# A change to a kernel

A Trainium2 kernel in Tile. Each change is traced through the code before it is run; then its result is given, and at the end why.

## The inputs

From the reference program:

~~~python
D_MODEL = 1024
BATCH = 1
SEQ = 1024
DEPTH = 1
MEM_LEN = 256
EPS = 1e-6
GLA_HEADS = 4
GLA_DK = 64
GLA_DV = 128
GLA_RANK = 16
GLA_TAU = 16.0
GLA_CHUNK = 64
SWA_HEADS = 8
SWA_KV_HEADS = 2
SWA_DH = 64
WINDOW = 128
REL_BUCKETS = 32
REL_MAX_DIST = 128
CROSS_HEADS = 4
CROSS_DH = D_MODEL // CROSS_HEADS
D_FF = 2816
CONV_WIDTH = 3
GLA_KW = GLA_HEADS * GLA_DK
GLA_VW = GLA_HEADS * GLA_DV
SWA_QW = SWA_HEADS * SWA_DH
SWA_KVW = SWA_KV_HEADS * SWA_DH
D_MIX = GLA_VW + SWA_QW
IN_SPLITS = (GLA_KW, GLA_KW, GLA_VW, GLA_VW, GLA_RANK, SWA_QW, SWA_KVW, SWA_KVW)
D_IN = 2320
kernel_name = "hybrid_gla_swa_parallel_heads"
_drawn_inputs = setup_inputs
def setup_inputs(seed: int = 0) -> dict:
    key = jax.random.key(seed)
    ks = jax.random.split(key, 24)
    f32 = jnp.float32
    def nrm(k, shape, scale):
        return jax.random.normal(k, shape, f32) * scale
    def gain(k, shape):
        return 1.0 + 0.02 * jax.random.normal(k, shape, f32)
    return {
        "x": nrm(ks[0], (BATCH, SEQ, D_MODEL), 1.0),
        "mem": nrm(ks[1], (BATCH, MEM_LEN, D_MODEL), 1.0),
        "norm_mix": gain(ks[2], (DEPTH, D_MODEL)),
        "w_in": nrm(ks[3], (DEPTH, D_MODEL, D_IN), D_MODEL ** -0.5),
        "w_alpha": nrm(ks[4], (DEPTH, GLA_RANK, GLA_KW), GLA_RANK ** -0.5),
        "b_alpha": nrm(ks[5], (DEPTH, GLA_KW), 0.1),
        "gla_gain": gain(ks[6], (DEPTH, GLA_DV)),
        "rel_bias": nrm(ks[7], (REL_BUCKETS, SWA_HEADS), 0.5),
        "sinks": nrm(ks[8], (DEPTH, SWA_HEADS), 0.5),
        "w_out": nrm(ks[9], (DEPTH, D_MIX, D_MODEL), D_MIX ** -0.5),
        "norm_cross": gain(ks[10], (DEPTH, D_MODEL)),
        "norm_mem": gain(ks[11], (DEPTH, D_MODEL)),
        "w_q_c": nrm(ks[12], (DEPTH, D_MODEL, D_MODEL), D_MODEL ** -0.5),
        "w_k_c": nrm(ks[13], (DEPTH, D_MODEL, D_MODEL), D_MODEL ** -0.5),
        "w_v_c": nrm(ks[14], (DEPTH, D_MODEL, D_MODEL), D_MODEL ** -0.5),
        "w_o_c": nrm(ks[15], (DEPTH, D_MODEL, D_MODEL), D_MODEL ** -0.5),
        "norm_ffn": gain(ks[16], (DEPTH, D_MODEL)),
        "w_up": nrm(ks[17], (DEPTH, D_MODEL, 2 * D_FF), D_MODEL ** -0.5),
        "conv_w": nrm(ks[18], (DEPTH, CONV_WIDTH, 2 * D_FF), CONV_WIDTH ** -0.5),
        "conv_b": nrm(ks[19], (DEPTH, 2 * D_FF), 0.01),
        "w_down": nrm(ks[20], (DEPTH, D_FF, D_MODEL), D_FF ** -0.5),
        "norm_final": gain(ks[21], (D_MODEL,)),
    }
def setup_inputs(seed=0):
    import zlib
    import numpy as np
    out = dict(_drawn_inputs(seed))
    spreads = {}
    factors = {'norm_mix': 3.032,
     'b_alpha': 2.792,
     'gla_gain': 6.208,
     'sinks': 28.939,
     'norm_cross': 8.0,
     'norm_mem': 8.0,
     'norm_ffn': 12.017,
     'conv_b': 24.029,
     'norm_final': 7.523}
    for name, (base, spread) in spreads.items():
        noise = np.random.default_rng([zlib.crc32(name.encode()), seed]).standard_normal(out[name].shape)
        drawn = base * np.exp(spread * noise) if base else spread * noise
        out[name] = __import__('jax').numpy.asarray(drawn.astype(out[name].dtype))
    for name, factor in factors.items():
        out[name] = (out[name] * factor).astype(out[name].dtype)
    return out
~~~

## The kernel

This version passes the check below. Parts that the changes do not touch are left out, as marked.

~~~python
import itertools
import math
from contextlib import ExitStack, contextmanager
import numpy as np
import concourse.bass as bass
import concourse.tile as tile
from concourse import mybir
from concourse.masks import make_identity
F32 = mybir.dt.float32
F32R = mybir.dt.float32r
BF16 = mybir.dt.bfloat16
I32 = mybir.dt.int32
AF = mybir.ActivationFunctionType
ALU = mybir.AluOpType
PSUM = bass.MemoryType.PSUM
DRAM = bass.MemoryType.DRAM
P = 128
T = 1024
D = 1024
NT = T // P
NK = D // P
MEM = 256
# ... lines 23 to 26 left out
NREL = 383
NW = 6
NPLAIN = 2
AHEAD = 2
# ... lines 31 to 44 left out
class Layer:
# ... lines 46 to 62 left out
    def stage(self, shape=(P, NK, P)):
        return self.wnew("st", shape, F32, 3)
# ... lines 65 to 73 left out
    def bank(self, role):
        return self.psum.tile([P, 512], F32, name=self.name("ps" + role), tag=role, bufs=self.roles[role])
    def split(self, src, hi, lo, gain=None):
        nc = self.nc
        if gain is None:
            h = nc.scalar.copy(out=hi, in_=src)
            l = nc.vector.tensor_tensor(out=lo, in0=src, in1=hi.bitcast(F32), op=ALU.subtract)
        else:
            h = nc.scalar.mul(out=hi, in_=src, mul=gain)
            l = nc.vector.scalar_tensor_tensor(out=lo, in0=src, scalar=gain, in1=hi.bitcast(F32),
                                               op0=ALU.mult, op1=ALU.subtract)
        return h, l
    def load(self, pieces, shape=(P, NK, P), alloc=None, parts=1, gains=None):
        st = self.fetch(pieces, shape)
        if gains is not None:
            self.nc.vector.tensor_tensor(out=st, in0=st, in1=gains.unsqueeze(2).to_broadcast(list(shape)),
                                         op=ALU.mult)
# ... lines 91 to 93 left out
        for c in range(0, shape[1], n):
            self.split(st[:, c:c + n], hi[:, c:c + n], lo[:, c:c + n])
        return hi, lo
    def fetch(self, pieces, shape=(P, NK, P)):
        st = self.stage(shape)
        for dst, src in pieces:
            self.fetched = self.nc.sync.dma_start(out=dst(st), in_=src)
        return st
    @staticmethod
    def columns(w, c0):
        return [(lambda t: t, w.rearrange("(kt p) c -> p kt c", p=P)[:, :, c0:c0 + P])]
    def load_cols(self, w, c0, gains=None):
        return self.load(self.columns(w, c0), gains=gains)
    def mm3(self, out, lh, ll, rh, rl, start, stop):
        mm = self.nc.tensor.matmul
        mm(out, lhsT=lh, rhs=rh, start=start, stop=False)
        mm(out, lhsT=lh, rhs=rl, start=False, stop=False)
        mm(out, lhsT=ll, rhs=rh, start=False, stop=stop)
    def proj_t(self, w, act, evac, order=range(NK), role="F"):
        hi, lo = w
        order = list(order)
        for h in range(2):
# ... lines 116 to 119 left out
            evac(slice(512 * h, 512 * h + 512), ps)
# ... lines 121 to 127 left out
    def rsqrt_steps(self, dst, ssq, n, width):
# ... lines 129 to 132 left out
        def guess():
            nc.vector.tensor_scalar(out=v, in0=ssq, scalar1=1.0 / n, scalar2=EPS, op0=ALU.mult, op1=ALU.add)
            nc.scalar.activation(out=t, in_=v, func=AF.Ln)
            nc.scalar.activation(out=y, in_=t, func=AF.Exp, scale=-0.5)
        def newton():
            nc.vector.tensor_tensor(out=t, in0=y, in1=y, op=ALU.mult)
            nc.vector.tensor_tensor(out=t, in0=t, in1=v, op=ALU.mult)
            nc.vector.tensor_scalar(out=t, in0=t, scalar1=-0.5, scalar2=1.5, op0=ALU.mult, op1=ALU.add)
            nc.vector.tensor_tensor(out=dst, in0=y, in1=t, op=ALU.mult)
        return guess, newton
    def sumsq(self, src, acc, n):
        junk = self.const.tile([P, T], BF16, name=self.name("junk"), tag="junk", bufs=1)
        self.nc.scalar.activation(out=junk[:, :n], in_=src, func=AF.Square, accum_out=acc)
    def broadcast_rows(self, cols, bc, halves=(0, 1), role="O"):
        nc = self.nc
        for h in halves:
            ps = self.bank(role)
            for i in range(4):
                nc.tensor.matmul(ps[:, i * P:(i + 1) * P], rhs=self.ident, start=True, stop=True,
                                 lhsT=cols[:, 4 * h + i:4 * h + i + 1].to_broadcast([P, P]))
            nc.scalar.copy(out=bc[:, 512 * h:512 * h + 512], in_=ps)
    def rstd_half(self, r, sq, half):
        ps = self.bank("O")
        for i in range(4 * half, 4 * half + 4):
            self.nc.tensor.matmul(ps[:, i:i + 1], lhsT=sq[:, i * P:(i + 1) * P], rhs=self.ones[:, 0:1],
                                  start=True, stop=True)
        sl = slice(4 * half, 4 * half + 4)
# ... lines 160 to 169 left out
    def act_set(self, s, after):
        with self.tc.issue_after(after.ins):
            self.nc.scalar.preload_act_table_set(s)
    def constants(self):
# ... lines 174 to 179 left out
        rows = [("norm_mix", a["norm_mix"], 8), ("norm_mem", a["norm_mem"], 8), ("norm_cross", a["norm_cross"], 8),
                ("norm_ffn", a["norm_ffn"], 8), ("gla_gain", a["gla_gain"], 1), ("conv_b", a["conv_b"], 44),
# ... lines 182 to 185 left out
        self.vec_at = 0
    def vectors(self, group, new, queue):
        nc, base = self.nc, self.vec_at
        v = new("vrows", [P, P], bufs=2)
        at = 0
        for nm, src, n in group:
            queue.dma_start(out=v[at:at + n, :], in_=src.rearrange("o (n p) -> (o n) p", p=P))
            self.col[nm] = base + at
            at += n
        ps = self.bank("O")
        nc.tensor.transpose(ps[:, :at], v[:at, :], self.ident[:at, :at])
        nc.vector.tensor_copy(out=self.vec[:, base:base + at], in_=ps[:, :at])
# ... lines 198 to 209 stand in the diff
        return self.vec[:, c:c + n]
    def v(self, nm, i=0):
        c = self.col[nm] + i
        return self.vec[:, c:c + 1]
    def swa_bias(self, new):
        nc, a = self.nc, self.a
        oh = new("prob", [BUCKETS + 1, NREL], bufs=4)
        nc.sync.dma_start(out=oh, in_=a["onehot"])
        rel = self.small("rel", [BUCKETS + 1, 8], bufs=1)
        nc.vector.memset(rel[BUCKETS:BUCKETS + 1], NEG)
        nc.sync.dma_start(out=rel[:BUCKETS], in_=a["rel_bias"])
        ps = self.bank("O")
# ... lines 222 to 227 left out
        for g in range(2):
            hs = slice(4 * g, 4 * g + 4)
            nc.sync.dma_start(out=skew[hs].rearrange("h (q i) -> h q i", i=NREL),
                              in_=line[hs].unsqueeze(1).to_broadcast([4, P, NREL]))
        src = skew[:, 127:127 + P * (NREL - 1)].rearrange("h (q i) -> q h i", i=NREL - 1)
        self.bias = [new("bias", [P, 4, 256], bufs=2) for _ in range(2)]
        for g in range(2):
            nc.sync.dma_start(out=self.bias[g], in_=src[:, 4 * g:4 * g + 4, 0:256])
# ... lines 236 to 245 left out
        nc.vector.tensor_scalar(out=self.nsink, in0=self.sink, scalar1=-1.0, scalar2=None, op0=ALU.mult)
# ... lines 247 to 263 left out
        parts = [[new("wg", [P, 3, MEM], F32R, 8) for _ in range(2)] for _ in range(3)]
# ... lines 265 to 275 left out
    def memory_parts(self, new):
# ... lines 277 to 281 left out
        weights, banks, keys = {}, [], []
        def room():
            return new("la", [P, 2, 512], F32R, 2)
        def save(t, src, ds, part):
            def high():
                nc.scalar.copy(out=t[:, 0], in_=src)
            def low():
                nc.vector.tensor_tensor(out=t[:, 1], in0=src, in1=t[:, 0].bitcast(F32), op=ALU.subtract)
                for q, d in enumerate(ds):
                    dst = d.rearrange("p (s x m) -> p s x m", s=2, x=2)[:, :, part]
                    nc.gpsimd.dma_start(out=dst, in_=t[:, :, q * MEM:(q + 1) * MEM].bitcast(F32))
            return high, low
        def prepare(n):
            if n < 8:
                c, k = 2 * (n // 4), 2 * (n % 4)
                shape, pieces = (P, 2, 512), [(lambda t: t, wv[:, k:k + 2, 256 * c:256 * c + 512])]
            else:
                shape, pieces = (P, NK, P), self.columns(a["w_k_c"][0], (n - 8) * P)
            st = self.fetch(pieces, shape)
            def high():
# ... lines 302 to 308 stand in the diff
            if n < 8:
                c, k = 2 * (n // 4), 2 * (n % 4)
                if k == 0:
                    banks[:] = [self.bank("O") for _ in range(2)]
                for i in range(2):
                    tk = slice(i * P, (i + 1) * P)
                    for q in range(2):
                        self.mm3(banks[i], mh[k + q][:, tk], ml[k + q][:, tk], wh[:, q], wl[:, q], k + q == 0,
                                 k + q == NK - 1)
                if k < NK - 2:
                    return []
                (h0, l0), (h1, l1) = (save(room(), banks[i], (v_d[c], v_d[c + 1]), i) for i in range(2))
# ... lines 321 to 334 left out
    def load_row(self, i, keep, new):
        t = keep("gr", (P, T), bufs=4) if i < 4 else new("prob", (P, T), bufs=4)
        self.nc.sync.dma_start(out=t, in_=self.a["x"][0, i * P:(i + 1) * P, :])
        return t
    def save_x(self, new):
        self.xt_d = self.dram.tile([NK, P, T], F32, name="xt_d")
        for k, (hi, lo) in enumerate(self.x):
            for h in range(2):
                sl = slice(512 * h, 512 * h + 512)
# ... lines 344 to 346 left out
    def row_weights(self, cols, ks=range(NK), alloc=None):
# ... lines 348 to 351 left out
        for g in range(ks.start, ks.stop, step):
            m = min(step, ks.stop - g)
            pieces, at = [], 0
            for c0, c in cols:
                pieces.append((lambda t, at=at, c=c: t[:, :, at:at + c], w[:, g:g + m, c0:c0 + c]))
                at += c
# ... lines 358 to 361 left out
    def row_tile(self, i, weights, evac, role="F"):
        n, hs, ls = weights
        ps = self.bank(role)
        tk = slice(i * P, (i + 1) * P)
        for k, (xh, xl) in enumerate(self.x):
            self.mm3(ps[:, :n], xh[:, tk], xl[:, tk], hs[k], ls[k], k == 0, k == NK - 1)
        evac(i, ps)
    def rows_a(self, keep, new):
        nc = self.nc
        self.ga = keep("ga", [P, NT, 16])
        self.sv = new("sv", [P, NT, P])
        self.gva = keep("gva", [P, NT, P])
        def evac(i, ps):
            r = self.rstd[:, i:i + 1]
            nc.scalar.mul(out=self.ga[:, i], in_=ps[:, 0:16], mul=r)
            for d, c in ((self.sv, 16), (self.gva, 144)):
                nc.vector.tensor_scalar(out=d[:, i], in0=ps[:, c:c + P], scalar1=r, scalar2=None, op0=ALU.mult)
# ... lines 379 to 381 left out
        def load_weights(k0, k1):
            st, at = self.stage((P, k1 - k0, n)), 0
            for c0, c in cols:
                nc.sync.dma_start(out=st[:, :, at:at + c], in_=w[:, k0:k1, c0:c0 + c])
                at += c
            return st
        hs, ls = [None] * NK, [None] * NK
        def split_weights(st, k0, k1):
            hi, lo = (self.wslot("w", (P, k1 - k0, n)) for _ in range(2))
            for k in range(k0, k1):
                hs[k], ls[k] = hi[:, k - k0], lo[:, k - k0]
                self.split(st[:, k - k0], hs[k], ls[k], self.v("norm_mix", k))
        xr = [self.load_row(0, keep, new)]
        st = [load_weights(0, 3), load_weights(3, 6)]
        xr.append(self.load_row(1, keep, new))
        st.append(load_weights(6, 8))
        xr += [self.load_row(i, keep, new) for i in range(2, NT)]
# ... lines 399 to 404 left out
        def transposed(i, k):
            tk = slice(i * P, (i + 1) * P)
            ps = self.bank("S").rearrange("p (k t) -> p k t", k=4)
            for q in range(4):
                nc.tensor.transpose(ps[:, q], xr[i][:, (k + q) * P:(k + q + 1) * P], self.ident)
            self.split(ps, xh[:, k:k + 4, tk], xl[:, k:k + 4, tk])
# ... lines 411 to 414 left out
        def products(ps, i, ks):
            tk = slice(i * P, (i + 1) * P)
            for k in ks:
                self.mm3(ps[:, :n], xh[:, k, tk], xl[:, k, tk], hs[k], ls[k], k == 0, k == NK - 1)
        e = mybir.EngineType
        with self.tc.manual_schedule(engines={e.PE, e.DVE, e.Activation}):
            transposed(0, 0)
            split_weights(st[0], 0, 3)
            transposed(0, 4)
            for i in range(NT):
                ps = self.bank("FO"[i % 2])
                cuts = (0, 3, 6, NK) if i == 0 else (0, NK)
                for k0, k1 in zip(cuts, cuts[1:]):
                    if i == 0 and k0:
                        split_weights(st[k0 // 3], k0, k1)
# ... lines 430 to 440 left out
    def rows_b(self, new, weights, between):
        n, hs, ls = weights
        self.gvb = [new("gvb", [P, 2, 384], bufs=4) for _ in range(NT // 2)]
        def part(ps, i, ks):
            tk = slice(i * P, (i + 1) * P)
            for k in ks:
                xh, xl = self.x[k]
                self.mm3(ps[:, :n], xh[:, tk], xl[:, tk], hs[k], ls[k], k == 0, k == NK - 1)
        def evac(i, ps):
            self.nc.vector.tensor_scalar(out=self.gvb[i // 2][:, i % 2], in0=ps[:, :n],
                                         scalar1=self.rstd[:, i:i + 1], scalar2=None, op0=ALU.mult)
# ... lines 452 to 457 left out
        for i in range(3, NT):
            b = self.bank("F")
            part(b, i, range(NK))
            evac(i, b)
            next(between, None)
    def gla_v(self, i, h):
        return self.gva[:, i] if h == 0 else self.gvb[i // 2][:, i % 2, P * (h - 1):P * h]
    def gate_silu(self, after):
        with self.tc.issue_after(after.ins):
            for t in self.gr:
                last = self.nc.scalar.activation(out=t, in_=t, func=AF.Silu)
        self.act_set(EXP_LN, last)
    def cols_in(self, t, w, scale):
        for _ in self.cols_parts(t, w, scale):
            pass
        return t
    def cols_parts(self, t, w, scale):
        hi, lo = w
        for h in range(2):
            sl = slice(512 * h, 512 * h + 512)
            ps = self.bank("F")
# ... lines 479 to 481 left out
            self.nc.vector.scalar_tensor_tensor(out=t[:, sl], in0=ps, scalar=scale, in1=self.rstd_bc[:, sl],
                                                op0=ALU.mult, op1=ALU.mult)
            yield
    def cols_gla(self, keep):
        w = self.a["w_in"][0]
        self.gk, self.gq, self.gr = [], [], []
        first = [self.load_cols(w, 256, self.mix_gains(0, NK))]
        def parts():
            for tiles, tag, c0, n, scale in ((self.gk, "gk", 256, 2, 1.0), (self.gq, "gq", 0, 2, 0.125),
                                             (self.gr, "gr", 1024, 4, 1.0)):
                for t in range(n):
                    dst = keep(tag, bufs=n)
                    tiles.append(dst)
                    weights = first.pop(0) if first else None
                    if weights is None and tiles is self.gk:
                        with self.tc.issue_after(self.masked.ins):
                            weights = self.load_cols(w, c0 + P * t, self.mix_gains(0, NK))
                    elif weights is None:
                        weights = self.load_cols(w, c0 + P * t, self.mix_gains(0, NK))
                    yield from self.cols_parts(dst, weights, scale)
# ... lines 502 to 511 left out
    def gla_gates(self, keep, new):
# ... lines 513 to 520 left out
        nc.vector.tensor_tensor(out=wal[64:96], in0=wf[64:96], in1=wal[64:96].bitcast(F32), op=ALU.subtract)
# ... lines 522 to 526 left out
        nc.vector.tensor_tensor(out=gs[:, :, 32:48], in0=self.ga, in1=gs[:, :, 0:16].bitcast(F32), op=ALU.subtract)
        at = new("prob", [96, T], F32R, 4)
        halves = [slice(0, 512), slice(512, 1024)]
        for h in range(2):
            ps = self.bank("S")
            for i in range(4):
                nc.tensor.transpose(ps[:96, i * P:(i + 1) * P], gs[:, 4 * h + i].bitcast(F32), self.ident)
            nc.vector.tensor_copy(out=at[:, halves[h]], in_=ps[:96])
        self.la = [keep("gr", bufs=4) for _ in range(2)]
        self.b = [keep("gr", bufs=4) for _ in range(2)]
# ... lines 537 to 539 left out
        for t in range(2):
            e = new("prob", [P, T], bufs=4)
            for sl in halves:
                ps = self.bank("S")
                nc.tensor.matmul(ps, lhsT=wal[:, t * P:(t + 1) * P], rhs=at[:, sl], start=True, stop=True)
# ... lines 545 to 547 left out
                nc.vector.scalar_tensor_tensor(out=self.la[t][:, sl], in0=ps, scalar=0.0, in1=e[:, sl], op0=ALU.min,
                                               op1=ALU.subtract)
            nc.vector.tensor_tensor_scan(out=self.b[t], data0=run, data1=self.la[t], initial=0.0, op0=ALU.mult,
# ... lines 551 to 554 left out
    def gla_decay_keys(self, keep):
        nc = self.nc
        self.ke = keep("ke", [P, 4, 2, 256])
        for t in range(2):
            b, d = self.chunks(self.b[t]), self.la[t]
            nc.vector.tensor_tensor(out=self.chunks(d), in0=b[:, :, 63:64].to_broadcast([P, 16, 64]), in1=b,
                                    op=ALU.subtract)
            nc.scalar.activation(out=d, in_=d, func=AF.Exp, scale=1.0 / 16)
            nc.vector.tensor_tensor(out=d, in0=d, in1=self.gk[t], op=ALU.mult)
            en = self.ke[:, 2 * t:2 * t + 2].rearrange("p g i c -> p (g i c)")
            nc.scalar.activation(out=en, in_=self.b[t], func=AF.Exp, scale=-1.0 / 16)
            nc.vector.tensor_tensor(out=self.gk[t], in0=self.gk[t], in1=en, op=ALU.mult)
# ... lines 567 to 574 left out
    def gla_decay_queries(self, keep):
        nc = self.nc
        self.dec = keep("dec", [P, 2, 16])
        for t in range(2):
# ... lines 579 to 581 left out
            nc.vector.tensor_tensor(out=self.gq[t], in0=self.gq[t], in1=eb, op=ALU.mult)
    def swa_fill(self, keep):
        columns = self.cols_gla(keep)
        def parts():
            for n in range(16):
                if n == 4:
                    self.gla_decay_keys(keep)
                elif n in (6, 7):
                    for g in (2 * n - 12, 2 * n - 11):
                        self.gla_key_rows(g)
                elif n == 8:
                    self.gla_decay_queries(keep)
                next(columns)
                yield
        return parts()
    def gla(self, new, prepare, multiply):
        nc = self.nc
        mixes = self.swa_mix()
        high, low, out = {}, {}, {}
        def weights(*parts):
            for n in parts:
                high[n], low[n] = prepare(n)
                if 6 <= n < 14:
                    with self.tc.issue_after(self.fetched.ins):
                        next(mixes)
        def splits(*parts):
# ... lines 608 to 614 stand in the diff
        def read(n):
            for f in out[n]:
# ... lines 617 to 634 stand in the diff
            states = self.gla_states(2, states[4], sums, new, newton)
# ... lines 636 to 643 stand in the diff
            parts(4, 5)
            weights(6)
            r, newton = self.gla_norm(po, new, high[6])
            states = self.gla_states(4, states[4], sums, new, newton)
            o = self.gla_scaled(po, r, new)
            low[6]()
# ... lines 650 to 659 stand in the diff
            weights(10)
            r, newton = self.gla_norm(po, new, high[10])
            states = self.gla_states(6, states[4], sums, new, newton)
            o = self.gla_scaled(po, r, new)
            low[10]()
            self.gla_mask(pa)
            read(8)
            read(9)
# ... lines 668 to 680 stand in the diff
            read(12)
            r, newton = self.gla_norm(po, new, high[15])
            low[15]()
            newton()
            read(13)
            o = self.gla_scaled(po, r, new)
            parts(15)
            read(14)
            read(15)
            gated = self.gla_gated(6, o, new)
            self.gla_split(6, gated)
        for u in range(2):
            for h in range(2):
# ... lines 694 to 696 left out
    def gla_state_sums(self, i):
        ps = [self.bank("S").rearrange("p (q t v) -> p q t v", q=2, t=2) for _ in range(2)]
        for q in range(2):
            for t in range(2):
                for c, p in ((0, 0), (1, 1), (0, 1), (1, 0)):
                    h = 2 * t + p
                    self.nc.tensor.matmul(ps[c][64 * p:64 * p + 64, q, t],
                                          lhsT=self.ke[64 * c:64 * c + 64, i // 2, q, 64 * h:64 * h + 64],
                                          rhs=self.gla_v(i + q, h)[64 * c:64 * c + 64], start=True, stop=True)
        return ps
    def gla_states(self, i, state, ps, new, between=None):
        nc = self.nc
        states = [state]
        for n in range(4):
            if n == 2 and between:
                between()
            nxt = new("S", [P, 2, P], bufs=5)
            for t in range(2):
                nc.vector.scalar_tensor_tensor(out=nxt[:, t], in0=state[:, t],
                                               scalar=self.dec[:, t, 2 * i + n:2 * i + n + 1],
                                               in1=ps[n % 2][:, n // 2, t], op0=ALU.mult, op1=ALU.add)
            state = nxt
            states.append(nxt)
# ... lines 720 to 755 stand in the diff
        for p in range(2):
            sq = new("lse", [P, 512], bufs=2).rearrange("p (n v) -> p n v", n=4)
            nc.scalar.activation(out=sq, in_=po[p], func=AF.Square)
            nc.vector.tensor_reduce(out=ssq[:, 4 * p:4 * p + 4], in_=sq, axis=mybir.AxisListType.X, op=ALU.add)
        if after:
            after()
        r = self.small("grs", [P, 8])
        guess, newton = self.rsqrt_steps(r, ssq, P, 8)
        guess()
        return r, newton
    def gla_scaled(self, po, r, new):
        o = [new("o", [P, 4, P], bufs=2) for _ in range(2)]
        for n in range(4):
            for p in range(2):
                self.scaled = self.nc.scalar.mul(out=o[p][:, n], in_=po[p][:, n], mul=r[:, 4 * p + n:4 * p + n + 1])
        return o
    def gla_gated(self, i, o, new):
        nc = self.nc
        tk = slice(i * P, (i + 2) * P)
        gated = []
        for u in range(2):
            pt = self.bank("S").rearrange("p (t q) -> p t q", t=2)
            for t in range(2):
# ... lines 779 to 787 stand in the diff
        sl = slice((i % 4) * P, (i % 4 + 2) * P)
        for u in range(2):
            hi, lo = self.og[u][i // 4]
            self.split(gated[u], hi[:, :, sl], lo[:, :, sl])
    def swa(self, new, fill):
        nc = self.nc
        self.ow_d = self.dram.tile([2, 2, 2, P, T], F32, name="ow_d")
        with self.tc.manual_schedule(engines={mybir.EngineType.PE}):
            probs, last = self.swa_softmax(0, new)
            for b in range(NT):
                done = probs
                if b < NT - 1:
                    probs, last = self.swa_softmax(b + 1, new)
                next(fill)
                pts = self.swa_transposed(b, done, new)
                next(fill)
                self.swa_values(b, pts, new)
        return last
# ... lines 806 to 809 left out
    def swa_softmax(self, b, new):
        nc = self.nc
        q = slice(b * P, (b + 1) * P)
        k0, nk = self.swa_keys(b)
        off = 256 - nk
        ps = [[self.bank("S").rearrange("p (t k) -> p t k", t=2) for _ in range(2)] for _ in range(2)]
        for u in range(2):
            for t in range(2):
                for g in range(2):
                    pr = slice(64 * g, 64 * g + 64)
                    nc.tensor.matmul(ps[u][g][:, t, :nk], lhsT=self.sq[2 * u + t][pr, q], rhs=self.sk[pr, k0:k0 + nk],
                                     start=True, stop=True)
        probs = []
        for u in range(2):
# ... lines 824 to 834 left out
            us = slice(4 * u, 4 * u + 4)
            nc.vector.scalar_tensor_tensor(out=nm, in0=mx, scalar=-1.0, in1=self.nsink[:, us], op0=ALU.mult,
                                           op1=ALU.min)
            den = self.small("den", [P, 4])
            for n in range(4):
                last = nc.scalar.activation(out=prob[:, n, :nk], in_=prob[:, n, :nk], func=AF.Exp,
# ... lines 841 to 843 left out
            last = nc.scalar.activation(out=es, in_=es, func=AF.Exp)
            nc.vector.tensor_tensor(out=den, in0=den, in1=es, op=ALU.add)
            nc.vector.reciprocal(out=den, in_=den)
            for n in range(4):
                nc.vector.tensor_scalar(out=prob[:, n, :nk], in0=prob[:, n, :nk], scalar1=den[:, n:n + 1],
                                        scalar2=None, op0=ALU.mult)
            probs.append(prob)
        return probs, last
    def swa_transposed(self, b, probs, new):
        nc = self.nc
        out = []
        for j in range(self.swa_keys(b)[1] // P):
            for g in range(2):
                pp = self.bank("S").rearrange("p (n q) -> p n q", n=4)
# ... lines 858 to 864 left out
    def swa_values(self, b, pts, new):
# ... lines 866 to 868 left out
        po = self.bank("O")
        for j in range(nb):
            for g in range(2):
                nc.tensor.matmul(po[64 * g:64 * g + 64], lhsT=self.sv[:, k0 // P + j, 64 * g:64 * g + 64],
                                 rhs=pts[2 * j + g], start=j == 0, stop=j == nb - 1)
        ow = [new("pts", [P, 512], F32R, 9) for _ in range(2)]
        self.split(po, *ow)
        for s, t in enumerate(ow):
            for u in range(2):
                dst = self.ow_d[s, u, b // 4].rearrange("p (t q) -> p t q", t=2)[:, :, (b % 4) * P:(b % 4 + 1) * P]
                src = t[:, 256 * u:256 * u + 256].bitcast(F32).rearrange("p (t q) -> p t q", t=2)
                nc.gpsimd.dma_start(out=dst, in_=src)
# ... lines 881 to 889 left out
    def mix_out(self, new, hcnew, o8):
        nc, a = self.nc, self.a
        tt = nc.vector.tensor_tensor
        sub, add = ALU.subtract, ALU.add
        t0, t1 = slice(0, 512), slice(512, 1024)
# ... lines 895 to 898 left out
        parts = {}
        ss = self.bc_tile("ss")
        def block(n, q, src):
# ... lines 902 to 904 left out
            self.split(src, hi, lo)
            self.qa.setdefault(n, []).append((hi, lo))
        for j in range(NK):
            c = slice(j * P, (j + 1) * P)
# ... lines 909 to 935 left out
            with self.tc.issue_after(self.turned.ins), self.tc.issue_after(self.scaled.ins):
# ... lines 937 to 946 left out
    def out_operands(self, new, hcnew):
        tt = self.nc.vector.tensor_tensor
        t0, t1 = slice(0, 512), slice(512, 1024)
# ... lines 950 to 957 left out
        def split(n, q, at, sl):
            hi, lo = pair(n, q)
            for i in range(2):
                self.split(self.oc[at + q + i][:, sl], hi[:, i], lo[:, i])
# ... lines 962 to 968 left out
        sub = ALU.subtract
# ... lines 970 to 1010 left out
    def query_sums(self, new):
        tiles = {n: [[new("sx", [P, 2, 512], F32R, 12) for _ in range(2)] for _ in range(2)] for n in ("s2", "s1", "s4")}
        for n, at, sl in (("s1", 4, slice(512, 1024)), ("s2", 0, slice(512, 1024)), ("s4", 4, slice(0, 512))):
# ... lines 1014 to 1020 left out
    def query_weights(self, h, new, b22=None):
# ... lines 1022 to 1028 left out
    def query_pair(self, weights, order, banks, tmp, o8, between=iter(())):
        nc, mm = self.nc, self.nc.tensor.matmul
# ... lines 1031 to 1037 left out
        ps, first = {}, order[1] == "4"
# ... lines 1039 to 1082 left out
    def scores(self, q, kt, g):
        ps = self.bank("S").rearrange("p (i k) -> p i k", i=2)
        for i in range(2):
            tk = slice((2 * g + i) * P, (2 * g + i + 1) * P)
# ... lines 1087 to 1089 left out
    def softmax(self, ps, g, cpnew):
# ... lines 1091 to 1094 left out
        pr = cpnew("cp", [P, 2, MEM], bufs=3)
# ... lines 1096 to 1103 left out
    def queries(self, new, tmp, cpnew, kvnew, o8):
        nc = self.nc
        q_d = self.dram.tile([2, 2, 2, P, T], F32, name="q_d")
        keep = lambda: kvnew("kt", [P, 2, 2, MEM], F32R)
        weights = self.query_weights(2, new, keep())
        sums = self.query_sums(new)
# ... lines 1110 to 1130 left out
    def cross(self, new, cpnew, o8, hcnew, q, q_d, probs, kt):
        nc, a = self.nc, self.a
        self.oc = []
        kts, vms, parts = {0: kt}, {}, {}
# ... lines 1135 to 1143 left out
        def transposed(h, g):
            if (h, g // 2) not in parts:
                parts[h, g // 2] = [new("pt", [P, 2, 512], F32R, 4) for _ in range(2)]
            pt = self.bank("TO"[g % 2]).rearrange("p (k q) -> p k q", k=2)
            pr = probs.pop((h, g))
# ... lines 1149 to 1198 left out
        first = self.out_first(plain, o8, lambda tag, shape, bufs: cpnew("cp", shape, bufs=3))
# ... lines 1200 to 1208 left out
        weights = self.out_weights(1, new)
# ... lines 1210 to 1213 left out
        for _ in early:
            pass
        for _ in middle():
# ... lines 1217 to 1247 left out
        for _ in range(2):
# ... lines 1249 to 1273 left out
    def out_pair(self, j, weights, h, tmp, role, order, between):
        nc = self.nc
        tt, mm = nc.vector.tensor_tensor, nc.tensor.matmul
# ... lines 1277 to 1280 left out
        at = dict(zip(order, (0, 1, 0, 2, 0, 2, 0) if j == 1 else (0, 1, 2, 0, 1, 2, 0)))
# ... lines 1282 to 1326 left out
    def cross_out(self, new, tmp, o8, weights, bc):
# ... lines 1328 to 1331 left out
        last = NK // 2 - 1
# ... lines 1333 to 1377 left out
        between = {0: lambda: self.rstd_half(rf, self.ss, 0), 1: lambda: next(g), 2: lambda: self.rstd_half(rf, self.ss, 1),
# ... lines 1379 to 1410 left out
        for to, t, of, u in ((x1, t1, x0, t1), (x0, t1, x0, t0), (x0, t0, x1, t1), (x1, t0, x0, t0)):
# ... lines 1412 to 1415 left out
        for n, half in which:
# ... lines 1417 to 1425 left out
    def up_plain(self, w, new, us=None):
# ... lines 1427 to 1440 left out
    def block_weights(self, w, cg, cv, wnew, halves, t14_first=False, by_dma=False):
        nc = self.nc
        tt = nc.vector.tensor_tensor
        src = w.rearrange("(kt p) c -> p kt c", p=P)
# ... lines 1445 to 1448 left out
        def parts(t, slot):
            hi, lo = slot(), slot()
            self.parted, _ = self.split(t, hi, lo)
            return [(hi[:, c:c + 4], lo[:, c:c + 4]) for c in range(0, t.shape[1], 4)]
# ... lines 1453 to 1536 left out
    def ffn_up(self, j, us, new):
# ... lines 1538 to 1540 left out
        last = nc.scalar.activation(out=yg, in_=yg, func=AF.Silu)
# ... lines 1542 to 1544 left out
    def down_loads(self, pre, hcnew):
# ... lines 1546 to 1551 left out
        def fetch(x, key, k, tile, count):
            x[key][k:k + count] = [tile[:, q] for q in range(count)]
            if x is a:
                src = self.g_d[n * key[1] + k:n * key[1] + k + count, :, 512 * key[0]:512 * key[0] + 512]
                src = src.rearrange("k p t -> p k t")
            else:
                src = self.a["w_down"][0, (n * key[0] + k) * P:(n * key[0] + k + count) * P,
# ... lines 1559 to 1573 left out
    def ffn_down(self, pre, hcnew):
        nc, n = self.nc, NJ // 2
        tt = nc.vector.tensor_tensor
        sub, add, mult = ALU.subtract, ALU.add, ALU.mult
# ... lines 1578 to 1586 left out
        def operand(src, new=None):
# ... lines 1588 to 1593 left out
        def product(ps, left, right, first, before=(), later=(), ops=(), tail=1, end=None):
            lows = {}
            def step(i, k, g, w):
                tk = slice(i * P, (i + 1) * P)
# ... lines 1598 to 1666 left out
        def finish(t, r, done, dc, todo, tc, queue=nc.gpsimd):
            def one():
# ... lines 1669 to 1710 left out
        def s1(k):
            mark = lows[max(k, AHEAD)]
# ... lines 1713 to 1727 left out
        before = [snapshot(x[i], c22[i], 4 + i, 1) for i in range(4)]
# ... lines 1729 to 1779 left out
    def run(self):
# ... lines 1781 to 1784 left out
        with xs:
            self.xnew = xs.enter_context(self.pool("xpool", "right"))
            with self.pool("keep") as keep:
                psums.enter_context(self.banks(F=2, S=4, O=2))
                self.constants()
                with self.pool("p1") as new:
# ... lines 1791 to 1800 left out
                    first = self.row_weights([(640, 384)], range(4))
# ... lines 1802 to 1819 left out
        with self.banks(F=3, S=3, T=1, O=1):
# ... lines 1821 to 1833 left out
            with self.pool("a", "right") as anew, self.pool("u", "right") as new, ExitStack() as wxs:
                with o8s:
                    with sqs:
# ... lines 1837 to 1839 left out
                        plain, first = self.plain_weights(1, hcnew), plain
# ... lines 1841 to 1890 left out
~~~

## The check

Each version is built for the chip and then run in the instruction-level simulator with its race detector on. The run must end, and the outputs must be finite and agree with the reference within bounds. A version can fail by a data race, a semaphore race, a deadlock, NaN or inf, wrong values, a read of memory that it has not written, or a refusal by the build. The simulator fills memory that was never written with NaN and refuses most reads of bytes that still belong to an earlier tile. Tile gives a tile its slot at its first write; tiles of one tag take their slots in the order in which the code first writes them, while other ready work may be reordered; a deadlock over slots is found when the kernel is built.

## Change 1, to the kernel above

~~~diff
--- before.py
+++ after.py
@@ -198,12 +198,13 @@
         self.vec_at += at
     def masks(self, keep):
         nc = self.nc
-        m = keep("mask", [P, P], F32)
-        self.mask_att = keep("mask_att", [P, P], I32)
+        m = keep("mask", [P, 64], F32)
+        self.mask_att = keep("mask_att", [P, 64], I32)
         nc.gpsimd.memset(m, 1.0)
-        nc.gpsimd.memset(m[0:64, 64:128], 0.0)
-        nc.gpsimd.affine_select(out=m, in_=m, pattern=[[1, P]], compare_op=ALU.is_ge, fill=0.0, base=0,
-                                channel_multiplier=-1)
+        for c in range(2):
+            half = m[64 * c:64 * c + 64]
+            nc.gpsimd.affine_select(out=half, in_=half, pattern=[[1, 64]], compare_op=ALU.is_ge, fill=0.0, base=0,
+                                    channel_multiplier=-1)
         nc.vector.tensor_copy(out=self.mask_att, in_=m)
     def mix_gains(self, k, n):
         c = self.col["norm_mix"] + k
@@ -302,7 +303,8 @@
                 weights[n] = self.wslot("wh", shape), self.wslot("wl", shape)
                 nc.scalar.copy(out=weights[n][0], in_=st)
             def low():
-                nc.vector.tensor_tensor(out=weights[n][1], in0=st, in1=weights[n][0].bitcast(F32), op=ALU.subtract)
+                return nc.vector.tensor_tensor(out=weights[n][1], in0=st, in1=weights[n][0].bitcast(F32),
+                                               op=ALU.subtract)
             return high, low
         def multiply(n):
             wh, wl = weights.pop(n)
@@ -608,7 +610,8 @@
             weights(*parts)
             for n in parts:
                 high[n]()
-                low[n]()
+                last = low[n]()
+            return last
         def parts(*which):
             for n in which:
                 out[n] = multiply(n)
@@ -617,18 +620,19 @@
                 f()
         self.og = [[tuple(self.xnew("x", [P, 2, 512], F32R, 16) for _ in range(2)) for _ in range(2)]
                    for _ in range(2)]
-        self.att2 = new("att", [P, 2, 4, P])
+        self.att2 = new("att", [P, 2, 4, 64])
         nc.gpsimd.memset(self.att2, 0.0)
         state = new("S", [P, 2, P], bufs=5)
         nc.gpsimd.memset(state, 0.0)
         with self.tc.manual_schedule(engines={mybir.EngineType.DVE, mybir.EngineType.Activation}):
             splits(0, 1, 2)
             sums, pa = self.gla_state_sums(0), self.gla_attention(0)
+            self.gla_mask(pa)
             states = self.gla_states(0, state, sums, new)
-            self.gla_mask(pa)
-            parts(0, 1)
-            splits(3, 4)
-            po = self.gla_products(0, states)
+            parts(0)
+            po = self.gla_inside(0)
+            parts(1)
+            self.gla_across(0, po, states, splits(3, 4))
             sums, pa = self.gla_state_sums(2), self.gla_attention(2)
             parts(2, 3)
             r, newton = self.gla_norm(po, new)
@@ -636,8 +640,9 @@
             o = self.gla_scaled(po, r, new)
             self.gla_mask(pa)
             splits(5)
+            po = self.gla_inside(2)
             gated = self.gla_gated(0, o, new)
-            po = self.gla_products(2, states)
+            self.gla_across(2, po, states, self.gated)
             sums, pa = self.gla_state_sums(4), self.gla_attention(4)
             read(3)
             self.gla_split(0, gated)
@@ -650,10 +655,11 @@
             self.gla_mask(pa)
             splits(7)
             gated = self.gla_gated(2, o, new)
-            parts(6, 7)
+            parts(6)
+            po = self.gla_inside(4)
+            parts(7)
             self.gla_split(2, gated)
-            splits(8, 9)
-            po = self.gla_products(4, states)
+            self.gla_across(4, po, states, splits(8, 9))
             sums, pa = self.gla_state_sums(6), self.gla_attention(6)
             read(7)
             parts(8, 9)
@@ -668,13 +674,14 @@
             splits(11)
             gated = self.gla_gated(4, o, new)
             parts(10, 11)
+            po = self.gla_inside(6)
             splits(12)
             parts(12)
             read(10)
             self.gla_split(4, gated)
-            splits(13)
+            mark = splits(13)
             read(11)
-            po = self.gla_products(6, states)
+            self.gla_across(6, po, states, mark)
             splits(14)
             parts(13, 14)
             weights(15)
@@ -720,36 +727,42 @@
         return states
     def gla_attention(self, i):
         nc = self.nc
-        pa = [self.bank("S").rearrange("p (n i) -> p n i", n=4) for _ in range(2)]
-        for q in range(2):
-            tk = slice((i + q) * P, (i + q + 1) * P)
-            for h in range(4):
-                t, p = h // 2, h % 2
-                pr = slice(64 * p, 64 * p + 64)
-                nc.tensor.matmul(pa[p][:, 2 * q + t], lhsT=self.gk[t][pr, tk], rhs=self.gq[t][pr, tk],
-                                 start=True, stop=True)
-        return pa
-    def gla_mask(self, pa):
-        mask = self.mask_att.unsqueeze(1).to_broadcast([P, 4, P])
-        for p in range(2):
-            self.nc.vector.copy_predicated(out=self.att2[:, p], mask=mask, data=pa[p])
-    def gla_products(self, i, states):
-        mm = self.nc.tensor.matmul
-        po = [self.bank("F").rearrange("p (n v) -> p n v", n=4) for _ in range(2)]
-        for q in range(2):
-            for t in range(2):
-                for p in range(2):
-                    first = q == t == 0
-                    mm(po[p][:, 2 * q + t], lhsT=self.att2[:, p, 2 * q + t], rhs=self.gla_v(i + q, 2 * t + p),
-                       start=first, stop=False, skip_group_check=not first)
+        pa = [self.bank("S")[:, :256].rearrange("p (n i) -> p n i", n=4) for _ in range(2)]
         for q in range(2):
             for t in range(2):
                 for c, p in ((0, 0), (1, 1), (0, 1), (1, 0)):
                     pr = slice(64 * p, 64 * p + 64)
                     c0 = (i + q) * P + 64 * c
-                    mm(po[p][64 * c:64 * c + 64, 2 * q + t], lhsT=self.gq[t][pr, c0:c0 + 64],
-                       rhs=states[2 * q + c][pr, t], start=False, stop=True, skip_group_check=q + t > 0)
+                    nc.tensor.matmul(pa[p][64 * c:64 * c + 64, 2 * q + t], lhsT=self.gk[t][pr, c0:c0 + 64],
+                                     rhs=self.gq[t][pr, c0:c0 + 64], start=True, stop=True)
+        return pa
+    def gla_mask(self, pa):
+        mask = self.mask_att.unsqueeze(1).to_broadcast([P, 4, 64])
+        for p in range(2):
+            self.nc.vector.copy_predicated(out=self.att2[:, p], mask=mask, data=pa[p])
+    def gla_inside(self, i):
+        po = [self.bank("F").rearrange("p (n v) -> p n v", n=4) for _ in range(2)]
+        for q in range(2):
+            for t in range(2):
+                for c, p in ((0, 0), (1, 1), (0, 1), (1, 0)):
+                    first, d, pr = q == t == 0, c ^ p, slice(64 * c, 64 * c + 64)
+                    self.inside = self.nc.tensor.matmul(
+                        po[p][64 * d:64 * d + 64, 2 * q + t], lhsT=self.att2[pr, p, 2 * q + t],
+                        rhs=self.gla_v(i + q, 2 * t + p)[pr], start=first, stop=False, skip_group_check=not first)
         return po
+    def gla_across(self, i, po, states, between):
+        for q in range(2):
+            for t in range(2):
+                for c, p in ((0, 0), (1, 1), (0, 1), (1, 0)):
+                    pr = slice(64 * p, 64 * p + 64)
+                    c0, d = (i + q) * P + 64 * c, c ^ p
+                    mm = self.nc.tensor.matmul(po[p][64 * d:64 * d + 64, 2 * q + t], lhsT=self.gq[t][pr, c0:c0 + 64],
+                                               rhs=states[2 * q + c][pr, t], start=False, stop=True,
+                                               skip_group_check=q + t > 0)
+                    if q == t == c == p == 0:
+                        info = mybir.DependencyInfo(mybir.DependencyClass.Sync, mybir.DependencyReason.DATA)
+                        for a, b in ((between, self.inside), (mm, between)):
+                            self.tc.add_manual_dep(a.ins, b.ins.name, info, reason="one row tile of a bank at a time")
     def gla_norm(self, po, new, after=None):
         nc = self.nc
         ssq = self.small("gssq", [P, 8])
@@ -779,9 +792,14 @@
                 for q in range(2):
                     self.turned = nc.tensor.transpose(pt[:, t, q * P:(q + 1) * P], o[t][:, 2 * q + u], self.ident)
             g = new("eb", [P, 2, 2 * P], bufs=2)
-            for t in range(2):
-                nc.vector.scalar_tensor_tensor(out=g[:, t], in0=pt[:, t], scalar=self.v("gla_gain"),
-                                               in1=self.gr[2 * u + t][:, tk], op0=ALU.mult, op1=ALU.mult)
+            def gate(out, src, gr):
+                self.gated = nc.vector.scalar_tensor_tensor(out=out, in0=src, scalar=self.v("gla_gain"), in1=gr,
+                                                            op0=ALU.mult, op1=ALU.mult)
+            gate(g[:, 0], pt[:, 0], self.gr[2 * u][:, tk])
+            turned = [x.rearrange("p (q c i) -> p c q i", q=2, c=2)
+                      for x in (g[:, 1], pt[:, 1], self.gr[2 * u + 1][:, tk])]
+            for c in range(2):
+                gate(turned[0][:, c], turned[1][:, 1 - c], turned[2][:, c])
             gated.append(g)
         return gated
     def gla_split(self, i, gated):
~~~

### Trace

1. Hunks in order.
- `masks`: `m` and `mask_att` shrink to [128, 64]; the memset of `m[0:64, 64:128]` goes; one `affine_select` per 64-partition half.
- `prepare.low` and `splits` return the last VectorE subtract.
- `att2` becomes [128, 2, 4, 64].
- `gla`: `gla_products` is cut into `gla_inside` and `gla_across`; both calls move among `parts`, `splits`, `gla_gated`; the first `gla_mask` moves ahead of `gla_states`.
- `gla_attention`: four 64×64 matmuls per (q, t) into columns 0:256 of two "S" banks.
- `gla_inside`, `gla_across`: two "F" banks, output partitions `64 * d` with `d = c ^ p`, two manual Sync edges.
- `gla_gated`: for t = 1 the chunks of `pt` are read swapped; `self.gated` is recorded.

2. Mask. Each half is filled with 1.0, then kept where column − channel ≥ 0. With the channel counted from the operand's first partition, partition 64 + j keeps columns i ≥ j, the causal triangle for chunk 1. With an absolute count, the upper half would be all zero. The Trainium skill does not say which count `affine_select` uses. The view `half` is sliced before the call with `base=0`, and the relative reading is taken. The operands are SBUF on GpSimd, starting at partitions 0 and 64. `tensor_copy` reads `m` after both selects, and the memset has written every byte.

3. `gla_attention`. Each (c, p) writes `pa[p][64c:64c+64, 2q+t]`, shape [64, 64]. The `lhsT` is keys `gk[t][pr, c0:c0+64]` and the `rhs` is queries of the same chunk. For i = 0, q = 0, c = 1: c0 = 64. For i = 6, q = 1, c = 1: c0 = 7·128 + 64 = 960, ending at 1024, in bounds. Output partitions are keys, columns are queries, matching the mask. Bank `pa[p]` is written only from row tile `64p`, so no bank sees two row tiles. All 128 partitions × 256 columns are written before `gla_mask` reads them. Each `start=True` clears bits only, and nothing accumulates here.

4. `gla_mask`. `copy_predicated` writes `att2[:, p]` [128, 4, 64] from `pa[p]` [128, 4, 64] under a mask of the same shape. Masked entries keep the 0.0 of `nc.gpsimd.memset(self.att2, 0.0)`. Each `gla_inside(i)` follows its `gla_mask(pa)` and precedes the next one in all four rounds, so it reads the right pair of tiles.

5. `gla_across`, indices. The loop gives (c, p, d): (0,0,0), (1,1,0), (0,1,1), (1,0,1). It uses queries `c0 = (i+q)·128 + 64c` and `states[2q + c]`, so chunk c lands at partitions `64(c ^ p)`. For p = 0 the chunks are in place. For p = 1 chunk 1 sits at partitions 0:64 and chunk 0 at 64:128. Bank `po[p]` is written from row tile `64p`.

6. `gla_inside`, indices. Same loop, `pr = slice(64c, 64c+64)`, output `po[p][64d:64d+64, 2q+t]`. The `lhsT` is `att2[pr, p, 2q+t]`, chunk c's keys by chunk c's queries, and the `rhs` is `gla_v(i+q, 2t+p)[pr]`, chunk c's values, [64, 128]. Chunk c lands at `64(c ^ p)`, as in step 5. The two halves of the sum agree on placement.

7. Accumulation flags. For q = t = 0 the four matmuls carry `start=True` and cover (bank 0, partitions 0:64), (bank 1, 0:64), (bank 1, 64:128), (bank 0, 64:128). The Trainium skill, "PSUM — Partial Sum Buffer", says a starting matmul clears the bits of its whole bank on the quadrants it writes and no others. Each half is therefore cleared once. The later (q, t) find clear bits in columns 128:512 and overwrite. `gla_across` finds set bits and adds. `parts(1)` and `parts(7)`, between the two halves, multiply into "O" banks for n < 8, so the bits in "F" survive.

8. `gla_gated`. `pt[:, t, q*128:(q+1)*128]` is the transpose of `o[t][:, 2q+u]`, so `t` here is the parity p. For t = 1 the columns hold chunk 1 then chunk 0. The view "p (q c i) -> p c q i" with `turned[1][:, 1 - c]` picks, for output chunk 0, columns 64:128 and 192:256, which hold chunk 0. `gr` is read at chunk c unswapped. Both c together write all of `g[:, 1]`. `gla_norm` and `gla_scaled` work per partition, so the swap passes through them unchanged. One tensor input is in PSUM, which is legal. The values are right.

9. Row tiles between inside and across. The edges are `between` after `self.inside`, then the first `mm` after `between`, both Sync. The Trainium skill, "TensorE: Matmul & The Clock Gate", states that matmuls complete in program order, so the last inside matmul completing covers the earlier ones. In round 2, `self.gated` is the last gate of `gla_gated(0)`. It needs the transposes of `o`. `gla_inside(2)` needs the "F" slots, released after `gla_scaled` reads the old `po`, and `gla_mask`, which stands before the gates on VectorE. No step of that chain waits on the gate, so no cycle forms. In rounds 0, 4 and 6 the marks are subtracts of `splits(3, 4)`, `splits(8, 9)` and `splits(13)`, all after the mask in VectorE order. The same holds there.

10. Do two row tiles meet within `gla_inside`? The row tile is `64c`, the bank is `p`. In issue order for one (q, t):
- bank 0, rows 0, partitions 0:64
- bank 1, rows 64, partitions 0:64
- bank 1, rows 0, partitions 64:128
- bank 0, rows 64, partitions 64:128

The second and third matmuls are neighbours, write the same bank, and come from different row tiles. The fourth and the first of the next (q, t) do the same on bank 0. No Sync edge lies inside this loop, and queue order lets different row tiles overlap. In `gla_state_sums`, `gla_attention` and `gla_across`, the bank index equals the row-tile index, so each bank has one row tile. `gla_inside` alone breaks that.

11. Do the quadrants close it? Rows `64c` write partitions `64(c ^ p)`, so within one bank the two row tiles always write disjoint quadrant pairs. The Trainium skill, "PSUM — Partial Sum Buffer", carries the vendor's statement that different row tiles cannot access one bank together without software ordering. It also records the measured TensorE error for one bank × quadrant, and keeps zero regions and engine collisions per bank × quadrant. Within `gla_inside`, bank 0 partitions 0:64 see only rows 0, and bank 1 partitions 0:64 only rows 64. Each bank × quadrant has one row tile. In `gla_across`, bank 1 partitions 0:64 come from rows 64, and bank 1 partitions 64:128 also from rows 64, where inside used rows 0. That change of row tile on one quadrant is what the edges of step 9 order. On the measured rule the line `d = c ^ p` closes the suspicion. On the bank-wide reading it stays open.

12. Slots. "F" has 2 slots and `po` now holds both earlier. Which role `multiply` uses for n ≥ 8 is in lines left out. Only `parts(12)` lies inside an open `po`; `parts(8, 9)` already ran with `po` held. "S" keeps 4 slots with the same allocation order. SBUF shrinks.

13. Weighing. Indices, swap, flags and edges close. The riskiest new access is the pair of neighbouring matmuls in `gla_inside` that write one bank from two row tiles, closed at quadrant granularity by `d = c ^ p`, with the inside-to-across switch closed by `add_manual_dep`. The open risks are a bank-wide collision rule, then the channel count of step 2. The forecast is a pass.

Verdict before the run: it passes the check (chance of passing: 62 in 100).

### Result

The version passed the check.

## Why change 1 passed

A near version failed with a data race:

~~~text
PsumBankConflict: PSUM bank conflict (core 0): PE WRITE(psF474_2729) and the earlier PE WRITE(psF474_2729) both use PSUM bank 6, partitions 64-95, and nothing orders them: the earlier instruction is PE instruction #1402 and engine PE is only synchronized with PE instructions through #1375. PSUM collision: two Tensor Engine matmuls from different row tiles (stationary operands at SBUF partitions 0 and 64, tiling mode 64x64) write the same PSUM bank quadrant (partitions 64-127 and 64-127) without ordering. The PE array runs different row tiles of one tiling mode concurrently; on trn2 this is NRT error 1004 (PSUM_COLLISION) at 4 or more fp32 columns per matmul and silently wrong sums at 1-2 col [cut]
~~~

From that version to this one:

~~~diff
--- before.py
+++ after.py
@@ -304,5 +304,6 @@
                 nc.scalar.copy(out=weights[n][0], in_=st)
             def low():
-                nc.vector.tensor_tensor(out=weights[n][1], in0=st, in1=weights[n][0].bitcast(F32), op=ALU.subtract)
+                return nc.vector.tensor_tensor(out=weights[n][1], in0=st, in1=weights[n][0].bitcast(F32),
+                                               op=ALU.subtract)
             return high, low
         def multiply(n):
@@ -610,5 +611,6 @@
             for n in parts:
                 high[n]()
-                low[n]()
+                last = low[n]()
+            return last
         def parts(*which):
             for n in which:
@@ -631,6 +633,5 @@
             po = self.gla_inside(0)
             parts(1)
-            splits(3, 4)
-            self.gla_across(0, po, states)
+            self.gla_across(0, po, states, splits(3, 4))
             sums, pa = self.gla_state_sums(2), self.gla_attention(2)
             parts(2, 3)
@@ -642,5 +643,5 @@
             po = self.gla_inside(2)
             gated = self.gla_gated(0, o, new)
-            self.gla_across(2, po, states)
+            self.gla_across(2, po, states, self.gated)
             sums, pa = self.gla_state_sums(4), self.gla_attention(4)
             read(3)
@@ -659,6 +660,5 @@
             parts(7)
             self.gla_split(2, gated)
-            splits(8, 9)
-            self.gla_across(4, po, states)
+            self.gla_across(4, po, states, splits(8, 9))
             sums, pa = self.gla_state_sums(6), self.gla_attention(6)
             read(7)
@@ -680,7 +680,7 @@
             read(10)
             self.gla_split(4, gated)
-            splits(13)
+            mark = splits(13)
             read(11)
-            self.gla_across(6, po, states)
+            self.gla_across(6, po, states, mark)
             splits(14)
             parts(13, 14)
@@ -751,5 +751,5 @@
                         rhs=self.gla_v(i + q, 2 * t + p)[pr], start=first, stop=False, skip_group_check=not first)
         return po
-    def gla_across(self, i, po, states):
+    def gla_across(self, i, po, states, between):
         for q in range(2):
             for t in range(2):
@@ -761,6 +761,7 @@
                                                skip_group_check=q + t > 0)
                     if q == t == c == p == 0:
-                        after = mybir.DependencyInfo(mybir.DependencyClass.Sync, mybir.DependencyReason.DATA)
-                        self.tc.add_manual_dep(mm.ins, self.inside.ins.name, after, reason="one row tile at a time")
+                        info = mybir.DependencyInfo(mybir.DependencyClass.Sync, mybir.DependencyReason.DATA)
+                        for a, b in ((between, self.inside), (mm, between)):
+                            self.tc.add_manual_dep(a.ins, b.ins.name, info, reason="one row tile of a bank at a time")
     def gla_norm(self, po, new, after=None):
         nc = self.nc
@@ -793,6 +794,6 @@
             g = new("eb", [P, 2, 2 * P], bufs=2)
             def gate(out, src, gr):
-                nc.vector.scalar_tensor_tensor(out=out, in0=src, scalar=self.v("gla_gain"), in1=gr, op0=ALU.mult,
-                                               op1=ALU.mult)
+                self.gated = nc.vector.scalar_tensor_tensor(out=out, in0=src, scalar=self.v("gla_gain"), in1=gr,
+                                                            op0=ALU.mult, op1=ALU.mult)
             gate(g[:, 0], pt[:, 0], self.gr[2 * u][:, tk])
             turned = [x.rearrange("p (q c i) -> p c q i", q=2, c=2)
~~~

The weak place is the switch from `gla_inside` to `gla_across`. With `d = c ^ p`, partitions 64:128 of `po[1]` are written from rows 0 inside and rows 64 across. On `po[0]` the rows are 64, then 0.

The deciding rule comes from the message: matmuls from different row tiles of one tiling mode must not write one bank quadrant unordered. It names partitions 64-127 twice and stationary operands at 0 and 64. The pair is likely an inside matmul with (c, p) = (0, 1) and its across counterpart; the round is not named.

The near version put one edge from `mm` directly on `self.inside`. PE was still synchronized only through #1375, short of #1402, so an edge between two TensorE instructions likely gave queue order alone.

The passing line is `for a, b in ((between, self.inside), (mm, between))`. A VectorE instruction, returned by `splits` or kept in `self.gated`, waits for the last inside matmul, and the first across matmul waits for it. The same matmul lines stand in both versions; this relay protects them.

The message counts per quadrant. The vendor statement on the skill page cited in step 11 forbids two row tiles in one bank at the same time, even on disjoint partitions. Neighbouring matmuls in `gla_inside` share a bank on disjoint quadrants, and on the chip that is not run.

The trace in hindsight. Step 11 decided it, with step 9: each bank quadrant has one row tile within `gla_inside`, and the edges order the switch. 

Step 11 named the switch on bank 1 and left out bank 0, partitions 64:128. Step 9 never asked why the edges pass through VectorE. It also assumed that later across matmuls queue behind the first. Step 13 ranked the switch second.

Step 2 rested on a guess about the channel count; the pass supports the relative count in the simulator. Step 12 rested on left-out lines for n ≥ 8; the build found no slot deadlock. The bank-wide doubt is settled for the checker only.

To carry over. When a change splits one PSUM accumulation into matmuls on 64-row tiles, list bank, output partitions and stationary start partition for each matmul. Where a bank quadrant changes row tile within one tiling mode, check that the order is a completion wait, here relayed through another engine, or an explicit drain, since a direct edge between the two matmuls left them unordered in the near version.
